# A change to a kernel

A Trainium2 kernel in raw Bass. Each change is traced through the code before it is run; then its result is given, and at the end why.

## The inputs

From the reference program:

~~~python
D_MODEL = 1024
BATCH = 1
SEQ = 256
DEPTH = 2
DEC_BATCH = 8
DEC_SEQ = 1
PAST_LEN = 256
PAGE_SIZE = 128
N_A_LAYERS = DEPTH // 2
N_B_LAYERS = DEPTH - N_A_LAYERS
N_DENSE = (DEPTH + 1) // 2
N_MOE = DEPTH // 2
GLA_HEADS = 4
GLA_KEY_DIM = D_MODEL // 2
GLA_VAL_DIM = D_MODEL
GLA_DK = GLA_KEY_DIM // GLA_HEADS
GLA_DV = GLA_VAL_DIM // GLA_HEADS
GLA_GATE_RANK = 16
GLA_GATE_NORM = 16.0
GLA_CHUNK = 64
GLA_IN_DIM = 2 * GLA_KEY_DIM + 2 * GLA_VAL_DIM + GLA_GATE_RANK
SB_HEADS = 16
SB_HEAD_DIM = D_MODEL // SB_HEADS
SB_QBLOCK = 128
SB_BIAS_INIT = -7.0
D_FF = 2816
N_EXPERTS = 8
TOP_K = 2
D_FF_EXPERT = 3584
EPS = 1e-6
kernel_name = "yoco_gla_stickbreaking_adaln_decoder_step"
~~~

The reference program's inputs, by name, type and shape:

~~~text
x_prompt: float32 [1, 256, 1024]
x_sample: float32 [8, 1, 1024]
cache_k: float32 [20, 128, 16, 64]
cache_v: float32 [20, 128, 16, 64]
state_gla: float32 [1, 8, 4, 128, 256]
page_table: int32 [8, 2]
c_prompt: float32 [1, 1024]
c_sample: float32 [8, 1024]
ada_w: float32 [2, 1024, 6144]
ada_b: float32 [2, 6144]
norm_mix: float32 [2, 1024]
norm_ffn: float32 [2, 1024]
gla_w_in: float32 [1, 1024, 3088]
gla_w_gate2: float32 [1, 16, 512]
gla_b_gate: float32 [1, 512]
gla_norm: float32 [1, 256]
gla_w_out: float32 [1, 1024, 1024]
kv_norm: float32 [1024]
kv_ada_w: float32 [1024, 2048]
kv_ada_b: float32 [2048]
kv_w: float32 [1024, 2048]
sb_w_q: float32 [1, 1024, 1024]
sb_b: float32 [1, 16]
sb_w_out: float32 [1, 1024, 1024]
ffn_w_gate_up: float32 [1, 1024, 5632]
ffn_w_down: float32 [1, 2816, 1024]
moe_w_router: float32 [1, 1024, 8]
moe_b_router: float32 [1, 8]
moe_w_gate_up: float32 [1, 8, 1024, 7168]
moe_w_down: float32 [1, 8, 3584, 1024]
final_norm: float32 [1024]
final_ada_w: float32 [1024, 2048]
final_ada_b: float32 [2048]
~~~

## The kernel

This version passes the check below. Parts that the changes do not touch are left out, as marked.

~~~python
from contextlib import ExitStack
import concourse.bass as bass
from concourse import mybir
ALU = mybir.AluOpType
ACT = mybir.ActivationFunctionType
AX = mybir.AxisListType
F32 = mybir.dt.float32
F32R = mybir.dt.float32r
U32 = mybir.dt.uint32
I32 = mybir.dt.int32
P = 128
D = 1024
# ... lines 13 to 16 left out
TT = 3
# ... lines 18 to 39 left out
CAP = 96
ROUNDS = 3
OUT = D // (ROUNDS + 1)
ROUNDS_AT = (3, 3, 2, 3, 3, 3, 3, 2)
CAP_AT = [STRIP * r for r in ROUNDS_AT]
LIGHT = [p for p in range(len(ROUNDS_AT)) if ROUNDS_AT[p] == 2]
E_RING = 6
TILE = 4096
MIX0, FFN0, MIX1, KV, FFN1, FINAL = range(6)
IN_GLA, IN_GLA_OUT, IN_FFN, IN_Q, IN_KV, IN_SB_OUT = range(6)
IN_OF = {MIX0: IN_GLA, FFN0: IN_FFN, MIX1: IN_Q, KV: IN_KV}
SHORT, SHORT_IN = list(IN_OF), list(IN_OF.values())
LONG_NO = {MIX0: 0, FFN1: 1, FINAL: 2}
ROOT_NO = {MIX0: 0, FFN0: 1, MIX1: 2, FFN1: 3, FINAL: 4}
SHIFT = {MIX0: 0, FFN0: 24, KV: 96, MIX1: 48, FFN1: 72, FINAL: 112}
SCALE = {MIX0: 8, FFN0: 32, KV: 104, MIX1: 56, FFN1: 80, FINAL: 120}
GAIN = {MIX0: 0, FFN0: 16, KV: 32, MIX1: 8, FFN1: 24, FINAL: 40}
GATE = {MIX0: 16, FFN0: 40, MIX1: 64, FFN1: 88}
GLA_GAIN, GLA_BIAS, VEC_B = 48, 50, 54
ADA_PARTS = ([(0,), (2,), (1,), (3,), (4,), (5,), (6, 7, 8, 9), (10, 11, 16, 17), (12, 13, 14, 15), (24, 25, 26, 27),
              (18, 19, 20, 21), (22,), (23,), (28, 29, 30, 31)])
PART_BANKS = (0, 1, 0, 1, 2, 3, 2, 4, 5, 4, 6, 7, 6, 3)
PART_OF = [part for part, blocks in enumerate(ADA_PARTS) for _ in blocks]
FIRST_OF = [PART_OF.index(part) for part in PART_OF]
LAST_OF = [FIRST_OF[i] + len(ADA_PARTS[PART_OF[i]]) - 1 for i in range(len(PART_OF))]
BESIDE_STATES = {1: 8, 3: 9}
BEHIND_SUMS = {FFN0: (10, 11), MIX1: (20, 21), KV: ()}
BESIDE_UP = {2: 12, 3: 13, 4: 14, 5: 15, 6: 16, 7: 17, 8: 18, 9: 19}
ADA_STARTS = (0, 4, 10, 22, 28, 30)
def parts_before(tile):
    return sum(last < tile for last in {LAST_OF[i] for i in range(len(LAST_OF))})
ADA_NEEDED = {m: parts_before(n) for m, n in {MIX0: 4, FFN0: 10, MIX1: 18, KV: 22, FFN1: 26, FINAL: 32}.items()}
STREAM = ([("ada", i) for i in range(4)] + [("gla_in", i) for i in range(6)] + [("ada", i) for i in range(4, 10)]
          + [("gla_out", i) for i in range(2)] + [("ffn_up", 0), ("ada", 10), ("ada", 11)]
          + [t for i in range(1, 11) for t in ([("ada", BESIDE_UP[i])] if i in BESIDE_UP else []) + [("ffn_up", i)]]
          + [("ffn_down", i) for i in range(6)]
          + [("sb_q", 0), ("ada", 20), ("ada", 21), ("sb_q", 1)]
          + [("kv", 0), ("kv", 1), ("k_cache", 0), ("kv", 2), ("kv", 3), ("k_cache", 1), ("k_cache", 2), ("k_cache", 3)]
          + [("ada", 22)] + [t for i in range(4) for t in (("ada", 23 + i), ("v_cache", i))] + [("ada", 27)]
          + [("sb_out", i) for i in range(2)] + [("ada", i) for i in range(28, 32)])
TILE_AT = {k: n for n, k in enumerate(STREAM)}
STAYS = {("ffn_up", 1): ("ada", 10), ("sb_q", 1): ("ada", 20)}
SLOT_AT, BEFORE = [], []
for tile in STREAM:
    SLOT_AT.append(SLOT_AT[TILE_AT[STAYS[tile]]] if tile in STAYS else (SLOT_AT[-1] + 1) % RING if SLOT_AT else 0)
    BEFORE.append(max((n for n, s in enumerate(SLOT_AT[:-1]) if s == SLOT_AT[-1]), default=None))
BASE = SLOT_AT[-1] + 1
OLD_SLOTS = [(BASE + j) % RING for j in range(RING)]
LAST_IN = [max(n for n, s in enumerate(SLOT_AT) if s == slot) for slot in OLD_SLOTS]
HALVES = ((0, 512), (2048, 384))
HALF_TILES = 4
UP_TILES = 4 * HALF_TILES
DOWN_CHUNKS = (4, 4, 4, 4, 3, 3, 3, 3)
PER_E = UP_TILES + len(DOWN_CHUNKS)
EARLY_TILE = ("ada", 30)
ROWS_TURN_AT = 21
ROWS_AT = 1
WEIGHTS_AT = 4
X_AT = (5, 7)
SPREAD_AT = (6, 8, 10)
PLACED_IN = {LIGHT[0]: range(LIGHT[0]), LIGHT[1]: range(LIGHT[0], len(ROUNDS_AT) - 1)}
PLACE_AT = {0: 12, 1: 14, 2: 5, 3: 7, 4: 9, 5: 11, 6: 13}
SAMPLES_AT = 18
WORK = 13 * 1024 + 96
WORK3 = WORK - 3 * P - SH
SPLIT = [t for t in STREAM if t[0] not in ("k_cache", "v_cache", "ada")]
UNIT_AT = {t: 4 * n for n, t in enumerate(SPLIT)}
LATE = [UNIT_AT[kind, 0] + m for kind in ("gla_in", "gla_out", "sb_out") for m in range(AHEAD)]
NU = 4 * len(SPLIT)
BLOCKS = ([("gla_in", i) for i in range(24)] + [("gla_out", i) for i in range(8)] + [("ffn_up", i) for i in range(44)]
          + [("ffn_down", i) for i in range(8)] + [("sb_q", i) for i in range(8)] + [("kv", i) for i in range(16)]
          + [("sb_out", i) for i in range(8)])
BLOCK_AT = {k: n for n, k in enumerate(BLOCKS)}
BY_ACT = ("gla_in", "kv", "sb_q")
NEVER = -1.0e30
ELSEWHERE = 1000.0
Q_ROWS = 3
PAGES_DURING = {4: (0, 0), 5: (0, 1), 6: (1, 0), 7: (1, 1), 9: (0, 2), 10: (0, 3), 11: (1, 2), 12: (1, 3), 14: (0, 4), 15: (0, 5)}
PAGES_AFTER = (((1, 4), (1, 5)), ((0, 6), (0, 7), (1, 6), (1, 7)))
ADA_DURING = {1: 22, 2: 23, 3: 24, 4: 25, 6: 26, 7: 27}
OWN_DURING = {2: 0, 3: 1, 5: 2, 6: 3}
TURNS = [(t, q) for q in range(4) for t in range(TT)]
TURN_AFTER = {5: 0, 6: 1, 7: 2, 9: 3, 10: 4, 11: 5, 13: 6, 14: 7, 15: 8}
# ... lines 123 to 129 stand in the diff
        def sb(name, shape, dt=F32):
            return ctx.enter_context(nc.sbuf_tensor(name, shape, dt))
        def sem(name):
            return ctx.enter_context(nc.semaphore(name))
        ring = [sb(f"ring{i}", [P, TILE]) for i in range(RING)]
        x = sb("x", [P, KC, T])
        h = sb("h", [P, KC, T])
        stage = ExitStack()
        s_hi, s_lo = [[stage.enter_context(nc.sbuf_tensor(f"s_{part}{i}", [P, GH, DV], F32)) for i in range(UNITS)]
                      for part in ("hi", "lo")]
        stage.close()
        stage = ExitStack()
        e_ring = [stage.enter_context(nc.sbuf_tensor(f"e_ring{i}", [P, TILE], F32)) for i in range(2)]
        stage.close()
        w_hi = [sb(f"w_hi{i}", [P, QUART], F32R) for i in range(UNITS)]
        w_lo = [sb(f"w_lo{i}", [P, QUART], F32R) for i in range(UNITS)]
        mod = sb("mod", [P, P, NC9])
        gain = sb("gain", [P, 6, KC, NC9])
        vec_a = sb("vec_a", [P, P])
        vec_b = sb("vec_b", [P, VEC_B])
        rstd = sb("rstd", [P, T])
        ea = sb("ea", [P, GH, NB])
        top_i = sb("top_i", [P, TT, 8], U32)
        most = sb("most", [P, 1], I32)
        w_router = sb("w_router", [P, KC, NE])
        sb_bias = sb("sb_bias", [P, SH])
        router_bias = sb("router_bias", [P, NE])
        ident = sb("ident", [P, P])
        ones = sb("ones", [P, P])
        neg_after = sb("neg_after", [P, P])
        before = sb("before", [P, P])
        neg_ones = sb("neg_ones", [P, P])
        upto = sb("upto", [P, C])
        tiny = sb("tiny", [P, 1])
        token_no = sb("token_no", [P, TT])
        of_sample = sb("of_sample", [P, NB])
        iota = sb("iota", [P, P])
        tmp8 = sb("tmp8", [P, KC, NB])
        c_pad = sb("c_pad", [P, KC, STRIP])
        ada_row = sb("ada_row", [P, 2, 512])
        psum = ctx.enter_context(nc.psum_tensor("psum", [P, 8 * 512], F32))
        pb = [psum[:, i * 512:(i + 1) * 512] for i in range(8)]
        stages = ctx.enter_context(ExitStack())
        def st_sb(stage, name, shape, dt=F32):
            return stage.enter_context(nc.sbuf_tensor(name, shape, dt))
        hh = st_sb(stages, "hh", [P, KC, T], F32R)
        hl = st_sb(stages, "hl", [P, KC, T], F32R)
        stage = ExitStack()
        big = st_sb(stage, "big", [P, 24, T])
        work = st_sb(stage, "work", [P, WORK])
        stage.close()
        def piece(at, shape, work=work):
            n = 1
            for s in shape[1:]:
                n *= s
            v = work[0:shape[0], at:at + n]
            if len(shape) == 3:
                v = v.rearrange("p (a b) -> p a b", a=shape[1])
            if len(shape) == 4:
                v = v.rearrange("p (a b c) -> p a b c", a=shape[1], b=shape[2])
            return v, at + n
        crow, at = piece(0, [NC9, D])
        csilu, at = piece(at, [NC9, D])
        at = 0
        la, at = piece(at, [P, GH, T])
        q_pad, _ = piece(0, [P, GH, NB * STRIP])
        t_abs, _ = piece(at, [P, GH, T])
        ke, _ = piece(at, [P, GH, TP])
        at += GH * T
        s0 = [piece(at + i * GH * DV, [P, GH, DV])[0] for i in range(S0)] + [part[i][:] for i in S_UNITS for part in (s_hi, s_lo)]
        cum, at = piece(at, [P, 32, HALF])
        qd, at = piece(at, [P, 32, HALF])
        kd, at = piece(at, [P, 32, HALF])
        qo, at = piece(at, [P, 16, HALF])
        ko, at = piece(at, [P, 16, HALF])
        qe, at = piece(at, [P, GH, TP])
        dec, at = piece(at, [P, 16])
        w_gate2, _ = piece(at, [GR, GH * DK])
        wr, _ = piece(at + GH * DK, [P, KC, GR])
        at += GH * DK + KC * GR
# ... lines 210 to 246 left out
        own, at = piece(at, [P, 8], work3)
# ... lines 248 to 284 left out
        place = st_sb(over_h_tok, "place", [CAP, 2, TP])
        over_h_tok.close()
        h_tok = st_sb(stage, "h_tok", [P, TT, D])
        place_s = st_sb(stage, "place_s", [CAP, NE, NB])
        slot_m = st_sb(stage, "slot_m", [P, NE, TT])
        slot_no = st_sb(stage, "slot_no", [P, CAP])
# ... lines 291 to 296 left out
        picks = st_sb(routing, "picks", [P, NE * TT, CAP], F32R)
        routing.close()
        row_bc = st_sb(gathered, "row_bc", [P, 3, D])
        xe_rows = st_sb(gathered, "xe_rows", [CAP, D])
        xe = st_sb(gathered, "xe", [P, KC, CAP])
        at = st_sb(gathered, "at", [P, FEC, CAP])
# ... lines 303 to 324 left out
        S = {}
# ... lines 326 to 328 left out
        named("consts", "c_zero", "small_loaded", "c_loaded", "x_loaded", "vec_turned", "vec_kept",
# ... lines 330 to 345 left out
              "lg_kept", "lg_turned", "rows_found", "rows_placed", "h_rows_sent", "expert_rows",
# ... lines 347 to 418 left out
        def ada_source(block):
            return ((A["ada_w"][block // 12], (block % 12) * 512) if block < 24 else
                    (A["kv_ada_w"], (block - 24) * 512) if block < 28 else (A["final_ada_w"], (block - 28) * 512))
# ... lines 422 to 432 left out
        def _(eng):
            eng.dma_start(crow[0:1, :], A["c_prompt"]).then_inc(S["c_loaded"], 16)
            eng.dma_start(crow[1:NC9, :], A["c_sample"]).then_inc(S["c_loaded"], 16)
            up, down = A["moe_w_gate_up"][0], A["moe_w_down"][0]
# ... lines 437 to 452 left out
            for n, (kind, i) in enumerate(STREAM):
# ... lines 454 to 458 left out
                if kind == "ada" and 4 <= i < 4 + NB * PAGES:
                    b, page = (i - 4) // PAGES, (i - 4) % PAGES
                    pages[b, page] = eng.value_load(A["page_table"][b:b + 1, page:page + 1], min_val=0,
                                                    max_val=A["cache_k"].shape[0] - 1)
                if BEFORE[n] is not None:
                    eng.wait_ge(*read_out(*STREAM[BEFORE[n]]))
                if kind in ("k_cache", "v_cache"):
                    cache = A["cache_k" if kind == "k_cache" else "cache_v"].rearrange("n s h d -> n s (h d)")
# ... lines 467 to 482 left out
                elif kind == "ffn_up":
                    w = A["ffn_w_gate_up"][0].rearrange("(k p) (s c) -> p k s c", p=P, s=2)[:, :, :, i * 256:(i + 1) * 256]
# ... lines 485 to 487 left out
                elif kind == "ffn_down":
                    half, r = i // DOWN_ROWS, i % DOWN_ROWS
                    k = chunks_of(kind, i)
                    eng.dma_start(cols8(dst)[:, 0:k, :], rows(A["ffn_w_down"][0], r * D, k, half * 512,
                                                              half * 512 + 512)).then_inc(landing, 16)
                else:
                    w = {"gla_in": A["gla_w_in"][0], "gla_out": A["gla_w_out"][0], "kv": A["kv_w"],
                         "sb_q": A["sb_w_q"][0], "sb_out": A["sb_w_out"][0]}[kind]
# ... lines 496 to 513 left out
        def _(eng):
# ... lines 515 to 540 left out
            for w, lo in ((A["ada_b"].rearrange("l (c p) -> (l c) p", p=P), 0),
                          (A["kv_ada_b"].rearrange("(c p) -> c p", p=P), 96),
                          (A["final_ada_b"].rearrange("(c p) -> c p", p=P), 112)):
                eng.dma_start(h[lo:lo + w.shape[0], 0, 0:P], w).then_inc(S["small_loaded"], 16)
            for w, lo in ((A["norm_mix"].rearrange("l (c p) -> (l c) p", p=P), 0),
                          (A["norm_ffn"].rearrange("l (c p) -> (l c) p", p=P), 16),
                          (A["kv_norm"].rearrange("(c p) -> c p", p=P), 32),
                          (A["final_norm"].rearrange("(c p) -> c p", p=P), 40),
                          (A["gla_norm"].rearrange("l (c p) -> (l c) p", p=P), GLA_GAIN),
                          (A["gla_b_gate"].rearrange("l (c p) -> (l c) p", p=P), GLA_BIAS)):
                eng.dma_start(h[lo:lo + w.shape[0], 1, 0:P], w).then_inc(S["small_loaded"], 16)
            eng.dma_start(wr[:], rows(A["gla_w_in"][0], 0, KC, 3072, 3088)).then_inc(S["small_loaded"], 16)
            eng.dma_start(w_router[:], rows(A["moe_w_router"][0], 0, KC, 0, NE)).then_inc(S["small_loaded"], 16)
            eng.dma_start(w_gate2, A["gla_w_gate2"][0]).then_inc(S["small_loaded"], 16)
            eng.dma_start(sb_bias[:], A["sb_b"][0].partition_broadcast(P)).then_inc(S["small_loaded"], 16)
            eng.dma_start(router_bias[:], A["moe_b_router"][0].partition_broadcast(P)).then_inc(S["small_loaded"], 16)
            src = A["state_gla"][0].rearrange("b h k v -> b k h v")
            dst = gla_sample[0].rearrange("b h k v -> b k h v")
            eng.wait_ge(S["scores_done"], 1)
            eng.wait_ge(S["exps_ready"], 8)
            for b in range(NB):
                if b == S0:
                    eng.wait_ge(S["unit_used"], UNIT_AT["gla_out", 0])
                eng.dma_start(s0[b], src[b]).then_inc(S[f"s0_moved{b}"], 16)
            for b in range(NB):
                eng.wait_ge(S["s_updated"], 2 * b + 2)
                eng.dma_start(dst[b], s0[b]).then_inc(S[f"s0_moved{b}"], 16)
            eng.wait_ge(S["state_ready"], NCH)
            eng.dma_start(gla_prompt[0, 0].rearrange("h k v -> k h v"), state[NCH - 1]).then_inc(S["state_stored"], 16)
            for b in range(NB):
                eng.wait_ge(S[f"s0_moved{b}"], 32)
            eng.wait_ge(S["state_stored"], 16)
            eng.wait_ge(S["hl_ready"], (IN_FFN + 1) * KC)
            eng.tensor_copy(ident_r[:], ident[:]).then_inc(S["att_consts"], 1)
            eng.tensor_scalar(sixty_fourth[:], ones[:], 1.0 / 64, None, ALU.mult).then_inc(S["att_consts"], 1)
            eng.tensor_scalar(never[:], neg_after[:], -NEVER, None, ALU.mult).then_inc(S["att_consts"], 1)
            eng.memset(sel_own, 0.0).then_inc(S["att_consts"], 1)
            for g in range(STRIPS):
                lo, at0 = g * STRIP, g % 2 * 2 + g // 2
                eng.wait_ge(S["att_consts"], 4 + 2 * g)
                eng.tensor_copy(own[lo:lo + STRIP, :],
                                ident[lo:lo + STRIP, lo + g % 2 * 8:lo + g % 2 * 8 + 8]).then_inc(S["att_consts"], 1)
                eng.wait_ge(S["att_consts"], 5 + 2 * g)
                eng.memset(sel_own[lo:lo + STRIP, at0:at0 + 1], 1.0).then_inc(S["att_consts"], 1)
            eng.wait_ge(S["qs_kept"], 1)
            eng.dma_start(q_scratch, qs_tok).then_inc(S["q_stored"], 16)
            eng.wait_ge(S["q_stored"], 16)
            eng.wait_ge(S["hl_ready"], (IN_KV + 1) * KC)
            def load_q(b):
                if b >= Q_ROWS:
                    eng.wait_ge(S["prod0_ready"], b - Q_ROWS + 1)
                    eng.wait_ge(S["prod1_ready"], b - Q_ROWS + 1)
                eng.dma_start(q_rows[b % Q_ROWS], q_scratch[b].partition_broadcast(P)).then_inc(S[f"q_row{b % Q_ROWS}_loaded"], 16)
            for b in range(NB):
                load_q(b)
            eng.wait_ge(S["kv_kept"], 12)
            for t, outs in ((0, (k_prompt, v_prompt)), (1, (k_prompt, v_prompt)), (2, (k_sample, v_sample))):
                for s, o in enumerate(outs):
                    flat = o.rearrange("b s h d -> (b s) (h d)")
                    lo = t * P if t < 2 else 0
                    eng.dma_start(flat[lo:lo + TOK[t], :],
                                  kvtok[0:TOK[t], t, s * D:(s + 1) * D]).then_inc(S["kv_stored"], 16)
            def expert_rows(e):
                n = CAP_AT[e]
                eng.indirect_dma_start(xe_rows[0:n, :], None, h_rows,
                                       bass.IndirectOffsetOnAxis(row_from[0:n, e:e + 1], 0)).then_inc(S["expert_rows"], 16)
            eng.wait_ge(S["most_ready"], 1)
            busiest = eng.value_load(most[0:1, 0:1], min_val=0, max_val=T)
            with eng.If(busiest <= cap):
                eng.wait_ge(S["h_rows_sent"], 16 * TT)
                eng.wait_ge(S["rows_placed"], 5)
                for e in range(1, NE):
                    eng.wait_ge(S["xe_turned"], 2 * e)
                    expert_rows(e)
            with eng.Else():
                for t in range(TT):
                    eng.wait_ge(S["y_kept"], 2 * t + 2)
                    dst_y = (y_prompt[0, t * P:(t + 1) * P, :] if t < 2 else y_sample.rearrange("b s d -> (b s) d"))
                    eng.dma_start(dst_y, ytok[0:TOK[t], t, :]).then_inc(S["y_stored"], 16)
            for b in range(NB):
                eng.wait_ge(S[f"s0_moved{b}"], 32)
            eng.wait_ge(S["state_stored"], 16)
            eng.wait_ge(S["kv_stored"], 16 * 6)
            eng.wait_ge(S["y_stored"], 16 * TT)
        @block.tensor
        def _(eng):
            eng.wait_ge(S["consts"], 11 + STRIPS)
            eng.wait_ge(S["c_silu"], 1)
            for k in range(KC):
                last = eng.transpose(pb[5][:, k * 16:k * 16 + NC9], csilu[:, k * P:(k + 1) * P], ident[0:NC9, 0:NC9])
            last.then_inc(S["c_turned"], 1)
            eng.wait_ge(S["x_loaded"], 16 * TT)
            for k in range(KC):
                if k >= 2:
                    eng.wait_ge(S["x_kept"], k - 1)
                for t in range(TT):
                    n = TOK[t]
                    last = eng.transpose(pb[6 + k % 2][:, t * P:t * P + n], xtok[0:n, t, k * P:(k + 1) * P], ident[0:n, 0:n])
                last.then_inc(S["x_turned"], 1)
            def has_unit(n):
                eng.wait_ge(S["lo_ready"], n + 1)
            def ada_turn(i):
                if i != LAST_OF[i]:
                    return
                part = PART_OF[i]
                eng.wait_ge(S["ada_copied"], part + 1)
                for j in range(4):
                    last = eng.transpose(part_bank(i)[:, j * P:(j + 1) * P], ada_row[:, part % 2, j * P:(j + 1) * P], ident[:])
                last.then_inc(S["ada_turned"], 1)
            def ada_strips(i, half):
                whole = len(ADA_PARTS[PART_OF[i]]) > 1
                for g in range(STRIPS):
                    at = half * STRIPS + g
                    k = 2 * (i - FIRST_OF[i]) + half if whole else at
                    last = eng.matmul(part_bank(i)[g * STRIP:(g + 1) * STRIP, :], c_pad[:, k, :],
                                      cols8(slot("ada", i))[:, at, :], start=half == 0 and i == FIRST_OF[i],
                                      stop=half == 1 and i == LAST_OF[i], skip_group_check=True)
                    if half == 1:
                        last.then_inc(S["ada_done"], 1)
            def ada_whole(i):
                landed(eng, "ada", i)
                ada_strips(i, 0)
                ada_strips(i, 1)
            def ada_behind(m):
                eng.wait_ge(S["ada_kept"], parts_before(BEHIND_SUMS[m][0]))
                for i in BEHIND_SUMS[m]:
                    ada_whole(i)
            def turn_behind(m, i):
                if i < len(BEHIND_SUMS[m]):
                    ada_turn(BEHIND_SUMS[m][i])
            def ada(lo, hi, ends=False):
                for u in range(lo, hi):
                    i, j = u // 4, u % 4
                    if j == 0 and i >= 1 and i in ADA_STARTS:
                        eng.wait_ge(S["ada_kept"], parts_before(i))
                    elif j == 0 and i >= 2 and i == FIRST_OF[i]:
                        eng.wait_ge(S["ada_kept"], parts_before(i - 1))
                    if j == 1:
                        landed(eng, "ada", i)
                    if j % 2 == 1:
                        ada_strips(i, j // 2)
                    if j == 1 and i not in ADA_STARTS:
                        ada_turn(i - 1)
                if ends:
                    ada_turn(hi // 4 - 1)
            eng.wait_ge(S["c_kept"], 1)
            ada(0, 4)
            eng.wait_ge(S["small_loaded"], 16 * 14)
            eng.transpose(pb[4][:, 0:P], h[:, 0, 0:P], ident[:])
            eng.transpose(pb[4][:, P:P + VEC_B], h[0:VEC_B, 1, 0:P], ident[0:VEC_B, 0:VEC_B]).then_inc(S["vec_turned"], 1)
            def sum_squares(m, squares=h):
                for k in range(KC):
                    eng.wait_ge(S["squared"], ROOT_NO[m] * KC + k + 1)
                    last = eng.matmul(pb[7][:, 0:T], ones[:], squares[:, k, :], start=k == 0, stop=k == KC - 1)
                last.then_inc(S["ss_done"], 1)
            eng.wait_ge(S["x_kept"], KC)
            sum_squares(MIX0, x_scaled)
            landed(eng, "ada", 1)
            ada_strips(1, 0)
            ada_turn(0)
            ada_strips(1, 1)
            ada_turn(1)
            eng.wait_ge(S["ada_kept"], 1)
            landed(eng, "ada", 2)
            ada_strips(2, 0)
            ada_strips(2, 1)
# ... lines 707 to 1056 left out
            for a in range(2):
                for k in range(4):
                    for t in range(TT):
                        n = TOK[t]
                        last = eng.matmul(pb[6 + a][:, k * CAP:(k + 1) * CAP], h_tok[0:n, t, (4 * a + k) * P:(4 * a + k + 1) * P],
# ... lines 1062 to 1065 left out
            with eng.If(busiest <= cap):
# ... lines 1067 to 1072 left out
                def turn_rows(bank0, n):
                    for a in range(2):
                        for k in range(4):
                            last = eng.transpose(pb[bank0 + a][:, k * CAP:k * CAP + n], xe_rows[0:n, (4 * a + k) * P:(4 * a + k + 1) * P],
# ... lines 1077 to 1088 left out
                def rounds(outs, tokens, j, k, width, first, stop, opens):
                    for r in range(ROUNDS):
# ... lines 1091 to 1095 left out
                        last = eng.matmul(outs[r][CAP:P, :], tokens[:, r * STRIP:(r + 1) * STRIP], rest, start=start, stop=stop,
# ... lines 1097 to 1114 left out
                def find_rows():
                    for lo, hi, value in ((0, 4, 3), (4, NE, 4)):
                        eng.wait_ge(S["rows_placed"], value)
                        for e in range(lo, hi):
                            for t in range(TT):
                                n = TOK[t]
                                last = eng.matmul(pb[4][0:CAP, 2 * e:2 * e + 2], picks[0:n, e * TT + t, :], token_r[0:n, t, :],
                                                  start=t == 0, stop=t == TT - 1)
                    last.then_inc(S["rows_found"], 2)
                def find_weights():
                    eng.wait_ge(S["gates_kept"], 1)
                    for e in range(NE):
                        for t in range(TT):
                            n = TOK[t]
                            last = eng.matmul(pb[5][0:CAP, e:e + 1], picks[0:n, e * TT + t, :].bitcast(F32), gate_tok[0:n, t, e:e + 1],
# ... lines 1130 to 1297 left out
        def _(eng):
# ... lines 1299 to 1315 left out
            for t in range(2):
                eng.dma_start(xtok[:, t, :], A["x_prompt"][0, t * P:(t + 1) * P, :]).then_inc(S["x_loaded"], 16)
            eng.dma_start(xtok[0:NB, 2, :], A["x_sample"].rearrange("b s d -> (b s) d")).then_inc(S["x_loaded"], 16)
# ... lines 1319 to 1571 left out
            def send_rows(t):
                eng.wait_ge(S["h_tok_kept"], 2 * t + 2)
                eng.dma_start(h_rows[t * P:t * P + TOK[t], :], h_tok[0:TOK[t], t, :]).then_inc(S["h_rows_sent"], 16)
# ... lines 1575 to 1583 left out
            def keep_rows(e, bank=3):
                n = CAP_AT[e]
                eng.wait_ge(S["xe_turned"], 2 * e + 1)
                eng.copy(xe[:, 0:4, 0:n], pb[bank][:, 0:4 * CAP].rearrange("p (k c) -> p k c", k=4)[:, :, 0:n]).then_inc(S["xe_act_kept"], 1)
# ... lines 1588 to 1592 left out
            with eng.If(busiest <= cap):
# ... lines 1594 to 1619 left out
                def keep_last_columns(y):
                    for r in range(ROUNDS):
                        eng.copy(y[r * STRIP:(r + 1) * STRIP, ROUNDS * OUT:D], psum[CAP:P, 6 * 512 + r * OUT:6 * 512 + (r + 1) * OUT])
                def keep_first_columns(y):
                    eng.copy(y[0:CAP, 0:ROUNDS * OUT], psum[0:CAP, 6 * 512:6 * 512 + ROUNDS * OUT]).then_inc(S["y_e_kept"], 1)
# ... lines 1625 to 1628 left out
                for e in range(NE - 1):
                    one_expert(e)
                    keep_rows(e + 1)
                    if e == LIGHT[0]:
                        eng.wait_ge(S["h_rows_sent"], 16 * TT)
# ... lines 1634 to 1683 left out
        def _(eng):
# ... lines 1685 to 2082 left out
            eng.tensor_scalar(slot_no[:], iota[:, 0:CAP], -ELSEWHERE, None, ALU.add)
# ... lines 2084 to 2117 left out
            def pick_rows(lo, hi):
                n = (hi - lo) * TT
                return eng.tensor_tensor(picks[:, lo * TT:hi * TT, :], slot_no[:].unsqueeze(1).to_broadcast([P, n, CAP]),
                                         slot_m[:, lo:hi, :].rearrange("p e t -> p (e t)").unsqueeze(2).to_broadcast([P, n, CAP]),
# ... lines 2122 to 2135 left out
            def keep_rows(e, bank=4):
                n = CAP_AT[e]
                eng.wait_ge(S["xe_turned"], 2 * e + 2)
                eng.tensor_copy(xe[:, 4:KC, 0:n],
                                pb[bank][:, 0:4 * CAP].rearrange("p (k c) -> p k c", k=4)[:, :, 0:n]).then_inc(S["xe_dve_kept"], 1)
# ... lines 2141 to 2155 left out
            with eng.If(busiest <= cap):
# ... lines 2157 to 2162 left out
                found = pb[4][0:CAP, 0:2 * NE].rearrange("p (e n) -> p e n", n=2)[:, :, 0]
                by_place = by_pair[0:CAP, :, :]
                link(eng.tensor_tensor(by_place, is_at[0:CAP, :, :], found.unsqueeze(1).to_broadcast([CAP, NE, NE]), ALU.mult))
                link(eng.tensor_reduce(size_key[0:CAP, :], by_place, AX.X, ALU.add))
                eng.tensor_copy(row_from[0:CAP, :], size_key[0:CAP, :]).then_inc(S["rows_placed"], 2)
# ... lines 2168 to 2178 left out
                def keep_weights():
                    eng.wait_ge(S["h_rows_sent"], 16 * TT)
                    link(eng.tensor_copy(row_no[0:CAP, 0, :], row_from[0:CAP, :]))
                    for t in (1, 2):
                        eng.tensor_scalar(row_no[0:CAP, t, :], row_no[0:CAP, 0, :], float(-t * P), None, ALU.add)
                    eng.wait_ge(S["weights_found"], 1)
                    link(eng.tensor_tensor(by_pair[0:CAP, :, :], is_at[0:CAP, :, :],
                                           pb[5][0:CAP, 0:NE].unsqueeze(1).to_broadcast([CAP, NE, NE]), ALU.mult))
                    link(eng.tensor_reduce(weight_at[0:CAP, :], by_pair[0:CAP, :, :], AX.X, ALU.add))
# ... lines 2188 to 2314 left out
def kernel(**inputs):
# ... lines 2316 to 2326 left out
    build(nc, ins, outs)
    r = _run(nc, [arrays], core_ids=[0])
    return tuple(r.results[0][f"out_{i}"] for i in range(len(_OUTS)))
~~~

## The check

Each version is built for the chip and then run in the instruction-level simulator with its race detector on. The run must end, and the outputs must be finite and agree with the reference within bounds. A version can fail by a data race, a semaphore race, a deadlock, NaN or inf, wrong values, a read of memory that it has not written, or a refusal by the build. The simulator fills memory that was never written with NaN and refuses most reads of bytes that still belong to an earlier tile. The race detector takes semaphore waits and drains, with what follows from them, as order. Queue order serves between TensorE's matmuls and transposes, except in the row-tile case below; on another engine it does not order a compute instruction's write after an earlier compute instruction's read, whatever the distance. It also counts as data races, when nothing orders them, two engines on one PSUM bank and 32-partition quadrant, reads included; two matmuls from different row tiles of one tiling mode into one bank and quadrant; and two Pool instructions in which different Q7 cores both read or both write the same 16 partitions, the cores being counted from each operand's start partition. A wait on an engine's compute instruction covers its earlier compute instructions. Most reads of SBUF or PSUM bytes last written under another tensor's name are refused, padding included.

## Change 1, to the kernel above

~~~diff
--- before.py
+++ after.py
@@ -123,7 +123,7 @@
 def split_source(i):
     blocks = ADA_PARTS[PART_OF[i]]
     return len(blocks) > 1 and blocks[2] != blocks[0] + 2
-def build(nc, A, O, cap=CAP):
+def build(nc, A, O, cap=40):
     y_prompt, y_sample, k_prompt, v_prompt, gla_prompt, k_sample, v_sample, gla_sample = O
     ctx = ExitStack()
     with ctx:
~~~

### Trace

1. The diff has one hunk: `def build(nc, A, O, cap=CAP):` becomes `cap=40`. It alters a Python default. It touches no buffer, PSUM bank, semaphore, shape or index directly. `CAP = 96` at module level stays.

2. Which value reaches the body? The printed caller is `build(nc, ins, outs)`, with no `cap`, so the body now has 40. The uses shown are `with eng.If(busiest <= cap):` on four engines: the one that calls `expert_rows` (Pool by its memsets and indirect DMA), TensorE, the engine with `eng.copy`, and the one with `eng.tensor_tensor`. All read the same closure variable, so the four comparisons change together.

3. Do any sizes follow the lower-case name? `place` is `[CAP, 2, TP]`, `picks` is `[P, NE * TT, CAP]`, `xe_rows` is `[CAP, D]`, `xe` is `[P, KC, CAP]`, and `CAP_AT` is `STRIP * r`. All use the constant. With STRIP = 32, since `ROUNDS` 3 fits 96 rows, CAP_AT stays 96 or 64. No allocation, slice or DMA extent moves, so space and bounds are unaffected in the printed lines.

4. Which way does the branch go? Tokens are 256 prompt and 8 sample, so T = 264. TOP_K = 2 gives 528 assignments over N_EXPERTS = 8, a mean of 66. If `most` holds the largest expert count, it is at least 66, and 66 <= 40 is false whatever the input. The load is bounded by `max_val=T`, 264, so its value is legal. Before the change the gathered path ran for a loaded `busiest` of up to 96; now the other arm always runs.

5. Could the engines disagree and hang? One engine in the If and another in the Else would leave waits such as `rows_placed` 5 unmet. The printed load is `eng.value_load(most[0:1, 0:1], ...)` after `most_ready`. The other three loads lie in left-out lines, but the comparison is the same expression against the same 40. Nothing printed splits them.

6. Does the printed Else arm wait on something only the If arm produces? Pool's Else has, for t = 0, 1, 2, `eng.wait_ge(S["y_kept"], 2 * t + 2)`, values 2, 4, 6, followed by a store of `ytok[0:TOK[t], t, :]` with `y_stored` +16. The row machinery, `expert_rows` for e = 1..7 and its waits on `xe_turned` and `rows_placed`, stays in the If arm and is skipped as a whole. The `y_kept` producers are in left-out lines.

7. Does the tail match? After the arms Pool waits `y_stored` 16 * TT = 48. The Else's three stores give 16, 32, 48, met exactly. `s0_moved` 32, `state_stored` 16 and `kv_stored` 96 come from DMAs before the branch. The tail closes on both arms.

8. Are the stored outputs complete? t = 0 and 1 write `y_prompt` rows 0 to 127 and 128 to 255; t = 2 writes 8 rows of `y_sample`. All 264 rows are written, so this arm is a full alternative producer of y and not an error exit.

9. What of work launched before the branch? `send_rows(t)` puts three DMAs from `h_tok` into `h_rows`, +16 each. The printed waits for 48 are in the If arms of Pool, of the copying engine and in `keep_weights`. If the calls precede the branch, does the Else arm overwrite h_tok bytes while those reads are in flight? A DMA read's completion semaphore gives that order; the Trainium skill's DMA page says only the full count shows that the data has landed. Where `send_rows` is called and what the Else arm places over `h_tok` are left out. This stays open as a possible B; no printed line writes those bytes in the Else.

10. Expert weights: which tiles the loading queue prefetches ahead of the branch, and in which order the Else arm uses `e_ring`, is left out. `UP_TILES` and `PER_E` do not depend on cap. The arithmetic of the Else arm for dense experts is likewise left out, so wrong values cannot be derived.

11. Weighing: the change certainly moves execution from the gathered arm to the fallback. The printed part of that arm is matched: y_kept 2/4/6, y_stored 48, all rows stored. The riskiest new access is the fallback's use of memory that `send_rows` may still read; no printed line shows a conflict, and none fully closes it. The forecast is a pass with reserve, a race next in line, then a hang or wrong values in the previously untaken arm.

Verdict before the run: it passes the check (chance of passing: 66 in 100).

### Result

The version failed with a semaphore race.

~~~text
SemaphoreRace: The program ends on core 0 but no engine of the core is ordered after these semaphore increments. Wait for each on core 0 before the program ends (a plain Pool drain also waits for Pool's own DMAs):
  semaphore $220 h_rows_sent: Activation (I-14353) (incremented it to 16), Activation (I-14359) (incremented it to 32), Activation (I-14363) (incremented it to 48)
~~~

## Trying a fix

The message says that the program ends with no engine ordered after the increments of `h_rows_sent` to 16, 32 and 48, all three issued from Activation. They are the three DMAs of `send_rows(t)`, t = 0 to 2, each adding 16. The printed waits for `16 * TT` = 48 all stand under `with eng.If(busiest <= cap):` or in `keep_weights`, defined there. `cap=40` set the fault off: the mean load is 528 / 8 = 66, so the Else arm always runs and skips them. The sends are issued all the same, so they likely precede the branch. A repair can supply a wait for 48 on the Else path. Pool's Else is the only such arm printed, and it ends in the program's tail. The tail's `y_stored` wait shows the form, but a wait inside the Else leaves the If arm as it was.

~~~diff
--- before.py
+++ after.py
@@ -614,4 +614,5 @@
                     expert_rows(e)
             with eng.Else():
+                eng.wait_ge(S["h_rows_sent"], 16 * TT)
                 for t in range(TT):
                     eng.wait_ge(S["y_kept"], 2 * t + 2)
~~~

Pool now waits for all three increments, 16 * 3 = 48, before the program ends, so each is covered. The sends were issued in the failing run, so the count is reached and no cycle arises: they do not depend on Pool's stores. The wait orders only Pool. Remaining risk: the Else arm of another engine may overwrite `h_tok`, or another semaphore may be left unwaited; the message named only this one, which favours a pass. Chance of passing: 86 in 100.

The patched version passed the check.

The run confirms that the missing wait was the whole fault that the check saw; the patched version was not run on a chip. The patch cures it: Pool's wait for 48 is real order behind the three DMAs. Standing first in the Else, it also holds the stores of y behind the sends, an order they did not need. The common tail, beside the `y_stored` wait, is another place to mend. That the sends precede the branch, marked as likely, rests on left-out lines. So does "so the Else arm always runs", written without step 4's condition on what `most` holds.

## Why change 1 failed

The rule that decides the case is the message's own: some engine must be ordered after every DMA's semaphore increment before the program ends. Being able to meet each wait in the tail does not satisfy it.

The common tail had no wait for `h_rows_sent` before the change either. The waits in the If arms protected these DMAs as long as that arm was taken.

Whether a chip is harmed is unclear and not run: the sends target the scratch `h_rows`, and the Else arm's printed stores take `ytok`. The Trainium skill's DMA page says that the full count means the data has landed.

The trace in hindsight. Step 7 went wrong. It asked whether the tail matches, checked that tail waits could be met, and concluded "The tail closes on both arms." It never asked the converse: whether every DMA's increment made outside the arms has a wait on both.

Step 9 held the needed fact, that the printed waits for 48 "are in the If arms of Pool, of the copying engine and in `keep_weights`". It then looked only for an overwrite of `h_tok`. `def send_rows(t)` is printed at the same indent as the following `with eng.If(busiest <= cap):`, so it is defined outside that arm. Together with the tail's list of semaphores, that shows the waits lost if the sends come before the branch; the message confirms that they ran on this path.

Step 8's "not an error exit" holds for the stores of y, but says nothing of DMAs to scratch. The mean of 66 in step 4 and the `y_stored` count of 48 recount correctly. The possible `h_tok` overwrite of step 9 was not reported for the patched version, which ran with the same cap.

To carry over. When a change makes a runtime branch go the other way, list the semaphore increments that still run on the new path, those of DMAs issued outside the arms and of scratch stores included. Check that some engine is ordered after each DMA's increment among them before the program ends, by a wait before the branch, on the newly taken arm or in the common tail, by what follows from other waits, or, for Pool's own DMAs, by a plain Pool drain.
